# A change to a kernel

A Trainium2 kernel in raw Bass. Each change is traced through the code before it is run; then its result is given, and at the end why.

## The inputs

From the reference program:

~~~python
D_MODEL = 1024
BATCH = 1
SEQ = 128
DEPTH = 4
DEC_BATCH = 1
DEC_SEQ = 128
PAST_LEN = 128
GRID_W = 64
N_MIXERS = 3
N_DN = (DEPTH + 2) // 3
N_SC = (DEPTH + 1) // 3
N_NA = DEPTH // 3
N_DENSE = (DEPTH + 1) // 2
N_MOE = DEPTH // 2
DN_DK = 128
DN_DV = 128
DN_HEADS = D_MODEL // DN_DK
DN_CONV = 3
DN_CHUNK = 64
SC_CONV = 3
NA_HD = 64
NA_HEADS = D_MODEL // NA_HD
WIN_H = 8
WIN_W = 16
NA_QB = WIN_W
NA_KB = 2 * WIN_W
D_FF = 2816
N_EXPERTS = 8
TOP_K = 2
D_FF_EXPERT = 1408
EPS = 1e-6
NEG_INF = -1e30
kernel_name = "hybrid_diffusion_trunk_step"
~~~

The reference program's inputs, by name, type and shape:

~~~text
x_prompt: float32 [1, 128, 1024]
x_sample: float32 [1, 128, 1024]
state_dn: float32 [1, 2, 2, 8, 128, 128]
cache_na_k: float32 [1, 1, 16, 128, 64]
cache_na_v: float32 [1, 1, 16, 128, 64]
c: float32 [1, 1024]
c_ctx: float32 [1024]
ada_w: float32 [4, 1024, 6144]
ada_b: float32 [4, 6144]
norm_mix: float32 [4, 1024]
norm_ffn: float32 [4, 1024]
dn_w_in: float32 [2, 1024, 4096]
dn_w_ab: float32 [2, 1024, 32]
dn_conv: float32 [2, 3, 3072]
dn_a_log: float32 [2, 2, 8]
dn_dt_bias: float32 [2, 2, 8]
dn_norm: float32 [2, 128]
dn_w_out: float32 [2, 1024, 1024]
sc_w_in: float32 [1, 1024, 3072]
sc_conv: float32 [1, 3, 1024]
sc_w_out: float32 [1, 1024, 1024]
na_w_qkv: float32 [1, 1024, 3072]
na_q_norm: float32 [1, 64]
na_k_norm: float32 [1, 64]
na_rpb: float32 [1, 16, 15, 31]
na_w_out: float32 [1, 1024, 1024]
ff_w_gu: float32 [2, 1024, 5632]
ff_w_down: float32 [2, 2816, 1024]
moe_router: float32 [2, 1024, 8]
moe_w_gu: float32 [2, 8, 1024, 2816]
moe_w_down: float32 [2, 8, 1408, 1024]
~~~

## The kernel

This version passes the check below. Parts that the changes do not touch are left out, as marked.

~~~python
from contextlib import ExitStack
import numpy as np
import concourse.bass as bass
from concourse import mybir
ALU = mybir.AluOpType
ACT = mybir.ActivationFunctionType
AX = mybir.AxisListType
F32 = mybir.dt.float32
P = 128
DM = 1024
KC = DM // P
T = 128
NT = 2 * T
DEPTH = 4
H = 8
# ... lines 16 to 34 left out
KIND = ["dn", "sc", "na", "dn"]
C_ID, C_ONE, C_TF, C_TB, C_BLK, C_NAM, C_IDC, C_LEV = 0, 128, 256, 384, 512, 640, 768, 832
# ... lines 37 to 60 left out
            x = C_LEV + (2 * l + d) * HB
            c[:, x:x + HB] = m[1 - d if l == 0 else d]
    c[:, C_RK:C_RK + NE * NE] = (np.arange(NE)[:, None] > np.arange(NE)[None, :]).reshape(-1)
    return c
N_IN = {"dn": 16, "sc": 12, "na": 12}
ADA_K, ADA_T = KC, 3
ADA_N = ADA_K * ADA_T
EARLY, GATES, CORE, NA_IN, NA_GATES = 8, 16, 48, 8, 16
def sequence(l):
# ... lines 70 to 76 stand in the diff
        for i, u in enumerate(units):
            mixed.append(u)
            if 1 <= i <= NA_IN:
                mixed.append(late[i - 1])
        units = mixed + late[NA_IN:]
    return units + [("out", i) for i in range(4)]
class Plan:
    def __init__(self):
        self.first, self.slot, self.before, self.arrived = [], [], [], []
        self.scratch, self.scratch_before, self.moe_slot, self.moe_before = {}, {}, {}, {}
        self.ada = {}
        holder, landed, ptr, held, k = [None] * SLOTS, [0] * SLOTS, 0, [], 0
        def add(n, dmas):
            nonlocal ptr
            for _ in range(n):
# ... lines 92 to 99 left out
        for l in range(DEPTH):
            f = {"in": {}, "out": {}}
            if KIND[l] != "sc":
# ... lines 103 to 106 left out
                self.scratch_before[l] = ("moe" if any(k == "moe" for k, _ in kinds) else
                                          max([m for _, m in kinds], default=None))
# ... lines 109 to 125 left out
PLAN = Plan()
DN_LAYERS = [l for l in range(DEPTH) if KIND[l] == "dn"]
def trunk(nc, a, outs):
    y_p, y_s, new_dn, new_k, new_v = outs
    with ExitStack() as ctx:
        def sb(name, shape):
            return ctx.enter_context(nc.sbuf_tensor(name, shape, F32))
        def sem(name):
            return ctx.enter_context(nc.semaphore(name))
        ring = sb("ring", [P, SLOTS, SLOT])
        xT = sb("xT", [P, KC, NT])
        hT = sb("hT", [P, KC, NT])
# ... lines 138 to 145 left out
        wab = sb("wab", [P, KC, 32])
        rout = sb("rout", [P, KC, NE])
        arow = sb("arow", [P, 32])
        sm = sb("sm", [P, 24, 32])
        ps = ctx.enter_context(nc.psum_tensor("ps", [P, 8, 512], F32))
        y_rows = nc.dram_tensor("y_rows", (RND * P, DM), F32, kind="Internal").ap()
        rpad = nc.dram_tensor("rpb_rows", (NH * 3, GRID_W * 127), F32, kind="Internal").ap()
        ident = cst[:, C_ID:C_ID + P]
        ones = cst[:, C_ONE:C_ONE + P]
        tri = [cst[:, C_TF:C_TF + P], cst[:, C_TB:C_TB + P]]
# ... lines 156 to 178 left out
        mixT = wk(0, KC, NT)
# ... lines 180 to 209 left out
        qT, kT, zT = wk(W1, KC, NT), wk(W2, KC, NT), wk(W3, KC, NT)
        vtok = wk(W4, H, 2, P)
        ktok = hT[:, 0:4, :].rearrange("p a b -> p (a b)").rearrange("p (h n) -> p h n", h=H)
# ... lines 213 to 215 left out
        slot_in = [sem(f"slot_in{i}") for i in range(SLOTS)]
        consts_in, x_in, par_in, c_in = sem("consts_in"), sem("x_in"), sem("par_in"), sem("c_in")
        small_in = sem("small_in")
        s0_in, ctx_in, rpb_in, rpb_rows, bias_in = (sem("s0_in"), sem("ctx_in"), sem("rpb_in"),
                                                    sem("rpb_rows"), sem("bias_in"))
        state_out = [sem("state_out0"), sem("state_out1")]
        kv_out, y_out = sem("kv_out"), sem("y_out")
        unit_done = sem("unit_done")
        p_pro, p_ss, p_gu, p_ab, p_at = (sem("p_" + n) for n in ("pro", "ss", "gu", "ab", "at"))
        d_ae, d_ar = sem("d_ae"), sem("d_ar")
        p_l2, p_vt, p_kt, p_ct, p_fin = (sem("p_" + n) for n in ("l2", "vt", "kt", "ct", "fin"))
        p_kk, p_w, p_ut, p_y, p_z, p_tz, p_o = (
            sem("p_" + n) for n in ("kk", "w", "ut", "y", "z", "tz", "o"))
        p_s, p_pt, p_av = sem("p_s"), sem("p_pt"), sem("p_av")
# ... lines 230 to 235 stand in the diff
        a_chain, a_pro, a_sq, a_rs, a_h, a_pj, a_sl, a_silu, a_l2sq, a_l2n, a_l2r, a_gate = (
            sem("a_" + n) for n in ("chain", "pro", "sq", "rs", "h", "pj", "sl", "silu", "l2sq", "l2n", "l2r", "gate"))
        a_dec, a_qe, a_ut, a_y, a_z, a_o = (sem("a_" + n) for n in ("dec", "qe", "ut", "y", "z", "o"))
        a_cp, a_exp, a_pt, a_mix = (sem("a_" + n) for n in ("cp", "exp", "pt", "mix"))
        o_z, filled = sem("o_z"), sem("filled")
        moe_in = [sem(f"moe_in{x}") for x in range(SLOTS)]
        moe = {n: sem(f"m_{n}") for n in
             ("p_gu", "p_tr", "p_dn", "p_ga", "p_ht", "p_rt", "p_yt", "p_gd", "p_td",
              "a_silu", "a_at", "a_y", "a_xg", "a_ht", "a_lg", "a_lo", "a_sd", "a_td",
              "d_act", "d_y", "d_g", "d_xg", "d_ht", "d_sel", "d_np", "d_lg", "d_idx", "d_yt", "d_ad", "y_out", "o_all", "o_but",
# ... lines 246 to 252 stand in the diff
        MIX0 = {0: 0, 1: 4, 3: 8}
        SMALL = {0: 48, 1: 64, 3: 112}
        FFN0 = {0: 0, 2: 22}
        FB = [0, 1, 7]
        GU_FREE = {0: 1, 1: 2, 4: 3, 5: 4, 2: 5, 3: 6, 6: 5, 7: 6}
        DN_FREE = {8: 2, 9: 3, 10: 4}
        GATE, UP, GATE_D, UP_D = [0, 4, 6], [1, 5, 7], 2, 3
        PG, PU = [0, 2, 0], [1, 3, 1]
# ... lines 261 to 265 left out
        def spread(pairs, x, n):
            at = n * pairs + x
            return (at + 1) * CORE // (n * H // 2) > at * CORE // (n * H // 2)
        def ps4(b):
            return ps[:, b, :].rearrange("p (c n) -> p c n", c=4)
        def sv(i, *dims):
            n = int(np.prod(dims))
            v = sm[:, i, 0:n]
            if len(dims) == 1:
                return v
            names = "abcd"[:len(dims)]
            return v.rearrange("p (%s) -> p %s" % (" ".join(names), " ".join(names)),
                               **dict(zip(names, dims)))
        DTB, EXPA, U_, BCP, MAX0, AU, EX, LN1, EB, G_, B1, BETA, GC, TG, EG, KD, NEG_EG, BKD = range(18)
# ... lines 280 to 291 left out
        def ROWS512(l, core=False):
            if KIND[l] == "na":
                return scratch(l, 4096, 512)
            return hT[:, 4:6, :].rearrange("p k n -> p (k n)") if core else scratch(l, 4608, 512)
        def CB(l, b): return scratch(l, 520 * b, 2, 2, 130)
        def CY(l, b): return scratch(l, 1040 + 512 * b, 2, NT)
        def SQ(l, b): return scratch(l, (7168 if KIND[l] == "na" else 2560) + 512 * b, 512)
        def RS(l, b): return scratch(l, (8192 if KIND[l] == "na" else 3584) + 512 * b, 512)
# ... lines 300 to 303 left out
        def pair(t, w):
            return t[:, 2 * w:2 * w + 2, :].rearrange("p c n -> p (c n)")
        block = ctx.enter_context(nc.Block())
        @block.sync
        def _(sp):
# ... lines 309 to 316 left out
            def free(kind, m):
# ... lines 318 to 322 left out
                elif kind == "unit":
                    sp.wait_ge(unit_done, m + 1)
# ... lines 325 to 348 left out
            for l in range(DEPTH):
# ... lines 350 to 388 left out
                if l % 2 == 0:
# ... lines 390 to 392 left out
                    with sp.Fori(1, DFF // DFE) as it:
                        for j in range(SLOTS):
                            sp.wait_ge(unit_done, it * SLOTS + (n0 + j - SLOTS + 1))
# ... lines 396 to 419 left out
        def _(po):
# ... lines 421 to 435 left out
            def dn_small(j):
                po.dma_start(wab[:], a["dn_w_ab"][j].rearrange("(k p) n -> p k n", p=P)).then_inc(small_in, 16)
                po.dma_start(arow[0:1, 0:16], a["dn_a_log"][j:j + 1].rearrange("o d h -> o (d h)")) \
                    .then_inc(small_in, 16)
                po.dma_start(arow[0:1, 16:32], a["dn_dt_bias"][j:j + 1].rearrange("o d h -> o (d h)")) \
                    .then_inc(small_in, 16)
            def dn_states(l):
                i, j = DN_LAYERS.index(l), l // 3
                if isinstance(PLAN.scratch_before[l], int):
                    po.wait_ge(unit_done, PLAN.scratch_before[l] + 1)
# ... lines 446 to 448 left out
                for h in range(H):
                    po.wait_ge(a_o, H * i + h + 1)
# ... lines 451 to 484 left out
            po.dma_start(rpad.rearrange("r (c u) -> r c u", u=127),
                         rpb_sb[0:48, None, :].to_broadcast([48, GRID_W, 127])).then_inc(rpb_rows, 16)
            dn_states(0)
            po.dma_start(rout[:], a["moe_router"][0].rearrange("(k p) n -> p k n", p=P)).then_inc(small_in, 16)
# ... lines 489 to 501 left out
            po.wait_ge(d_vt, VT0[2] + 2)
# ... lines 503 to 510 left out
            po.dma_start(rout[:], a["moe_router"][1].rearrange("(k p) n -> p k n", p=P)).then_inc(small_in, 16)
            experts(3)
            for out in state_out:
                po.wait_ge(out, 8 * H * len(DN_LAYERS))
        @block.tensor
        def _(pe):
            def mm(out, lhsT, rhs, start=True, stop=True, **kw):
                return pe.matmul(out, lhsT, rhs, start=start, stop=stop, **kw)
# ... lines 519 to 522 left out
            for b in range(4):
                for k in range(2):
                    for g in range(2):
                        c = 2 * b + k
                        ins = pe.transpose(ps[:, 2 + b, (2 * k + g) * P:(2 * k + g + 1) * P],
                                           xtok[:, g, c * P:(c + 1) * P], ident)
                ins.then_inc(p_pro, 1)
            pe.wait_ge(c_in, 32)
            pe.transpose(ps[:, 1, 0:16], prow[0:16, 8, :], ident[0:16, 0:16]).then_inc(p_pro, 1)
            ada_next, ada_turned = [0], [0]
            def ada_turn(tr, buf):
                t = ada_turned[0]
                ada_turned[0] += 1
                pe.wait_ge(d_ae, t + 1)
                for c in range(4):
                    ins = pe.transpose(ps[:, tr, c * P:(c + 1) * P], buf[:, c * P:(c + 1) * P], ident)
                ins.then_inc(p_at, 1)
            def ada(acc, tr, buf):
                i = ada_next[0]
                ada_next[0] += 1
                n, k = PLAN.ada[i], i % ADA_K
                if k == 0 and ada_turned[0] < i // ADA_K:
                    ada_turn(tr, buf)
                arrive(n)
                for q in range(4):
                    ins = mm(ps[32 * q:32 * q + 2, acc, :], csil[:, :, k],
                             ring[:, PLAN.slot[n], 512 * q:512 * q + 512], k == 0, k == ADA_K - 1)
                ins.then_inc(unit_done, 1)
            def norm(s):
                for k in range(KC):
                    if k % 2 == 0:
                        pe.wait_ge(a_sq, 4 * s + k // 2 + 1)
                    ins = mm(ps[:, 7, 0:NT], ones, hT[:, k, :], k == 0, k == KC - 1)
# ... lines 556 to 562 stand in the diff
                    for k in range(KC):
                        if s is not None and c == 0:
                            pe.wait_ge(d_h, 8 * s + k + 1)
# ... lines 566 to 571 stand in the diff
                for i in range(4):
                    if i >= 2:
                        pe.wait_ge(d_x, 8 * l + i - 1)
                    project(PLAN.first[l]["out"][i], i % 2, mixT)
            def sums(l, w, src_bank, mat):
                pe.wait_ge(a_l2sq, L20[l] + w + 1)
                if w >= 2:
                    pe.wait_ge(a_l2n, L20[l] + w - 1)
                mm(ps[:, src_bank, :], mat, SQ(l, w % 2)).then_inc(p_l2, 1)
# ... lines 581 to 623 stand in the diff
                    for d in range(2):
                        for g in range(2):
                            yield 2 * d + g, d, g
                def cols(b, c):
                    return ps[:, b, c * P:(c + 1) * P]
                def s_kk(h, p, hd, X, Y, Z):
                    if hd % H < 2:
                        pe.wait_ge(d_gate, 3 * i + 3)
                    if h >= 2:
                        pe.wait_ge(a_o, hd - 1)
                    for c, d, g in combos():
                        k = (2 * d + g) * H + h
                        mm(cols(X, c), sv(G_, 32)[:, k:k + 1].to_broadcast([P, P]), tri[d])
                    for g in range(2):
                        q, kk = qT[:, h, g * P:(g + 1) * P], kT[:, h, g * P:(g + 1) * P]
                        mm(cols(Y, g), kk, kk)
                        mm(cols(Y, 2 + g), kk, q)
                    for d in range(2):
                        ins = mm(cols(Z, d), kT[:, h, P:NT], S0(l)[:, d, h, :])
# ... lines 643 to 660 left out
                    def f(h, p, hd, X, Y, Z):
                        pe.wait_ge(a_ut, nth(hd, lev - 1, LEV))
                        for c, r in blocks():
                            ins = mm(ps[r, X, HB * c:HB * c + HB], AT(l, p)[r, c, r], UT(l, p)[r, 0, c, :])
                        ins.then_inc(p_w, 1)
                    return f
                def s_ut(lev):
                    def f(h, p, hd, X, Y, Z):
                        pe.wait_ge(d_m, nth(hd, lev - 1, LEV - 1))
                        last = lev == LEV - 1
                        if not last:
                            for c, r in blocks():
                                mm(utps(Y, 0, c, r), UT(l, p)[r, 1, c, :], MW(l, p)[r, c, :], False, False,
                                   skip_group_check=True)
                        for c, r in blocks():
                            ins = mm(utps(Y, 1, c, r), MW(l, p)[r, c, :], UT(l, p)[r, 1, c, :], False, last,
                                     skip_group_check=True)
                        ins.then_inc(p_ut, 1)
# ... lines 679 to 726 left out
            def shortconv(l):
                u = PLAN.first[l]["in"]
                for n in range(12):
                    j, part = n // 3, n % 3
                    if n >= 2:
# ... lines 732 to 734 left out
                        else:
                            pe.wait_ge(a_pj, PJ0[l] + 2 * (m // 3) + m % 3 + 1)
                    project(u[n], n % 2, hT, 2 * l if n == 0 else None)
                pe.wait_ge(d_mix, MIX0[l] + 4)
            def attention(l):
                u = PLAN.first[l]["in"]
                for w in range(12):
                    if w >= 2:
                        pe.wait_ge(a_pj, PJ0[l] + w - 1)
# ... lines 744 to 753 left out
                pe.wait_ge(a_pj, PJ0[l] + 12)
                for m in range(4):
                    if m >= 2:
                        pe.wait_ge(d_vt, VT0[l] + m - 1)
# ... lines 758 to 762 left out
                pe.wait_ge(d_ar, ada_turned[0])
# ... lines 764 to 768 left out
                pe.wait_ge(d_vt, VT0[l] + 4)
                pe.wait_ge(d_l2, L20[l] + 8)
# ... lines 771 to 776 left out
                pe.wait_ge(d_ar, ada_turned[0])
# ... lines 778 to 817 left out
            def experts(l):
                s, i, q0 = 2 * l + 1, l // 2, done[0]
                mm(ps[:, 1, 0:P], ones, tri[0])
                pe.wait_ge(small_in, SMALL[l] + (16 if l == 3 else 0))
# ... lines 822 to 836 left out
                mm(ps[:, 3, 8:16], ones, sel[:, 0, :], False, True, skip_group_check=True).then_inc(moe["p_rt"], 1)
                mm(ps[:, 0, 0:8], ones, sel[:, 0, :], True, False)
                mm(ps[:, 0, 0:8], ones, sel[:, 1, :], False, True).then_inc(moe["p_rt"], 1)
# ... lines 840 to 998 left out
            def ffn(l):
# ... lines 1000 to 1015 left out
                def down(it, j, start=False, stop=False):
# ... lines 1017 to 1021 left out
                    return ins.then_inc(unit_done, 1)
# ... lines 1023 to 1056 left out
        def _(act):
            chained = [0]
            def link(ins):
                chained[0] += 1
                ins.then_inc(a_chain, 1)
                act.wait_ge(a_chain, chained[0])
            def f(out, in_, fn, **kw):
                return act.activation(out, in_, fn, **kw)
# ... lines 1065 to 1067 left out
            f(csil[:].rearrange("p g k -> p (g k)"), sv(LG, 16), ACT.Silu).then_inc(a_pro, 1)
            def norm(s):
                act.preload_act_table_set("natural_log_exp_and_others")
                for b in range(4):
# ... lines 1072 to 1075 left out
                    f(hT[:, 2 * b:2 * b + 2, :], xT[:, 2 * b:2 * b + 2, :], ACT.Square).then_inc(a_sq, 1)
# ... lines 1077 to 1080 left out
                for k in range(KC):
                    act.wait_ge(d_nx, 4 * s + k // 2 + 1)
                    f(hT[:, k, P:NT], mixT[:, k, P:NT], ACT.Identity, scale=gscs[:, l, m, k, 1:2],
                      bias=mods[:, l, 24 * m + k, 1:2]).then_inc(a_h, 1)
            def groups(l, srcs, w0, scale, ready):
                n = len(srcs)
                def square(w):
                    ready(w)
                    if w >= 2:
                        act.wait_ge(p_l2, L20[l] + w0 + w - 1)
                    f(SQ(l, (w0 + w) % 2), srcs[w], ACT.Square).then_inc(a_l2sq, 1)
                act.preload_act_table_set("natural_log_exp_and_others")
                square(0)
                for w in range(n):
                    if w + 1 < n:
                        square(w + 1)
                    v = w0 + w
                    act.wait_ge(p_l2, L20[l] + v + 1)
                    if v >= 2:
                        act.wait_ge(d_l2, L20[l] + v - 1)
                    f(RS(l, v % 2), ps[:, 2 + v % 2, :], ACT.Ln, scale=scale, bias=eps[:, 0:1]).then_inc(a_l2n, 1)
                    act.wait_ge(a_l2n, L20[l] + v + 1)
                    f(RS(l, v % 2), RS(l, v % 2), ACT.Exp, scale=-0.5).then_inc(a_l2r, 1)
            def deltanet(l):
                i = DN_LAYERS.index(l)
# ... lines 1106 to 1136 stand in the diff
                    act.wait_ge(p_kk, hd + 1)
                    act.wait_ge(d_dec, hd + 1)
                    f(flat(TT(l, p)), flat(TT(l, p)), ACT.Exp).then_inc(a_dec, 1)
                    f(QE(l, p), ps4(X)[:, 1:4:2, :], ACT.Exp).then_inc(a_qe, 1)
                def s_ut(lev):
                    def g(h, p, hd, X, Y):
                        act.wait_ge(p_ut, nth(hd, lev, LEV))
                        first = 256 if lev == LEV - 1 else 0
                        last = 256 if lev == 0 else 512
                        f(UT(l, p).rearrange("p u c n -> p (u c n)")[:, first:last], ps[:, Y, first:last],
                          ACT.Copy).then_inc(a_ut, 1)
                    return g
                def s_y(h, p, hd, X, Y):
                    act.wait_ge(p_y, hd + 1)
                    f(flat(MM(l, p)), ps[:, X, :], ACT.Copy).then_inc(a_y, 1)
                def s_z(h, p, hd, X, Y):
                    act.wait_ge(p_z, hd + 1)
                    f(TT(l, p)[HB:P, 0:2, :], ps4(Y)[HB:P, 0:2, :], ACT.Copy, scale=-1.0)
                    f(TT(l, p)[0:HB, 2:4, :], ps4(Y)[0:HB, 2:4, :], ACT.Copy, scale=-1.0).then_inc(a_z, 1)
                def s_o(h, p, hd, X, Y):
# ... lines 1157 to 1159 left out
                    f(mixT[:, h, :], ps[:, Y, 0:NT], ACT.Copy)
                    f(flat(STG(l, p)), ps[:, Y, NT:2 * NT], ACT.Copy).then_inc(a_o, 1)
                steps = [s_qe] + [s_ut(x) for x in range(LEV)] + [s_y, s_z, s_o]
                for h0 in range(0, H, 2):
                    for step in steps:
                        for p in range(2):
                            step(h0 + p, p, H * i + h0 + p, 2 + 2 * p, 3 + 2 * p)
                groups(l, [pair(mixT, m) for m in range(4)], 8, 1.0 / P,
                       lambda w: act.wait_ge(a_o, H * (i + 1)) if w == 0 else None)
            def shortconv(l):
                u = PLAN.first[l]["in"]
                for j in range(4):
                    if j >= 2:
                        act.wait_ge(d_mix, MIX0[l] + j - 1)
                    for part, t in ((0, sc_b), (1, sc_c)):
                        act.wait_ge(unit_done, u[3 * j + part] + 1)
                        f(t[:, j % 2].rearrange("p c n -> p (c n)"), ps[:, (3 * j + part) % 2, :],
                          ACT.Copy).then_inc(a_pj, 1)
            def attention(l):
                u = PLAN.first[l]["in"]
                dest = [pair(t, w) for t in (qT, kT, mixT) for w in range(4)]
                for w in range(12):
                    act.wait_ge(unit_done, u[w] + 1)
                    f(dest[w], ps[:, w % 2, :], ACT.Copy).then_inc(a_pj, 1)
                groups(l, [pair(qT, w) for w in range(4)] + [pair(kT, w) for w in range(4)], 0, 1.0 / HD,
                       lambda w: act.wait_ge(a_pj, PJ0[l] + 12) if w == 0 else None)
# ... lines 1186 to 1202 left out
                def after(j):
                    p = j % 2
                    act.wait_ge(p_pt, j + 1)
                    f(PT(p)[:, 0, :], ps[:, 4, 0:384], ACT.Copy).then_inc(a_pt, 1)
                    act.wait_ge(p_av, j + 1)
                    f(mixT[:, j, :], ps[:, 6 + p, 0:NT], ACT.Copy).then_inc(a_mix, 1)
# ... lines 1209 to 1215 left out
            def experts(l):
# ... lines 1217 to 1219 left out
                for m in range(0, 4, 2):
                    act.wait_ge(moe["p_ht"], 4 * i + m + 1)
                    f(h_tok[:, m // 2, 0:512], ps[:, 4 + m, :], ACT.Copy).then_inc(moe["a_ht"], 1)
                def tokens(q):
                    act.wait_ge(moe["p_ga"], q * 2 + (2 * i + 1))
                    f(xg[:, 0:4, :].rearrange("p k n -> p (k n)"), ps[:, 7, :], ACT.Copy).then_inc(moe["a_xg"], 1)
                def gated(q, s, first):
# ... lines 1227 to 1230 left out
                    f(mg_s[:, 0:DW], ps[:, PG[s], 0:DW], ACT.Silu).then_inc(moe["a_silu"], 1)
                def turned(q, s, first):
# ... lines 1233 to 1235 left out
                    f(ma_T[:, s, 0:2 * P + CAP], ps[:, 6, 0:2 * P + CAP], ACT.Copy).then_inc(moe["a_at"], 1)
                def output(q):
                    act.wait_ge(moe["p_dn"], q * 4 + 4)
                    act.wait_ge(moe["y_out"], q * 64 + 64)
                    f(y_w[:, 0:512], ps[:, 4, :], ACT.Copy).then_inc(moe["a_y"], 1)
# ... lines 1241 to 1266 left out
                def gated_wide(q, s):
# ... lines 1268 to 1272 left out
                    f(mg_s, ps[:, PG[s], 0:GW], ACT.Silu).then_inc(moe["a_silu"], 1)
                def turned_wide(q, s):
                    act.wait_ge(moe["p_tr"], q * 3 + (s + 1))
                    act.wait_ge(moe["p_dn"], q * 4)
                    f(ma_T[:, s, :], ps[:, 6, 0:GW], ACT.Copy).then_inc(moe["a_at"], 1)
                def wide(r):
# ... lines 1279 to 1284 left out
                    f(mg_s[:, 0:DW], ps[:, 7, 0:DW], ACT.Silu).then_inc(moe["a_sd"], 1)
# ... lines 1286 to 1289 left out
                    f(ma_Td, ps[:, 6, 0:DW], ACT.Copy).then_inc(moe["a_td"], 1)
# ... lines 1291 to 1308 left out
                for g in range(2):
                    ins = f(y_lo[:, g, :], y_lo[:, g, :], ACT.Copy, scale=w_hi_lo[:, g, 1:2])
                ins.then_inc(moe["a_lo"], 1)
            def ffn(l):
                c0 = FFN0[l]
                def unit(it, j, first):
# ... lines 1315 to 1317 left out
                    f(gate_s[:, j % 3, :], ps[:, FB[j % 3], 0:NT], ACT.Silu).then_inc(a_silu, 1)
# ... lines 1319 to 1327 left out
                (experts if l % 2 else ffn)(l)
        @block.vector
        def _(dve):
            chained = [0]
            def link(ins):
                chained[0] += 1
                ins.then_inc(d_chain, 1)
                dve.wait_ge(d_chain, chained[0])
            tt, ts, stt, cp = dve.tensor_tensor, dve.tensor_scalar, dve.scalar_tensor_tensor, dve.tensor_copy
            dve.memset(eps[:], EPS)
            dve.memset(ps[:, 0, :], 0.0)
            for b in range(4):
                dve.wait_ge(p_pro, b + 1)
                cp(pair(xT, b), ps[:, 2 + b, :]).then_inc(d_pro, 1)
            dve.wait_ge(p_pro, 5)
            cp(sv(LG, 16), ps[:, 1, 0:16]).then_inc(d_pro, 1)
            def parameters():
                dve.wait_ge(p_pro, 6)
                dve.wait_ge(consts_in, 16)
                for k, r in enumerate(ROWS):
                    ins = cp(par[:, k, 0:r], ps[:, 4 + k // 4, (k % 4) * P:(k % 4) * P + r])
                link(ins)
                link(ts(sv(GQ, 2)[:, 0:1], ones[:, 0:1], float(HD) ** -0.5, None, ALU.mult))
            ada_out, ada_in = [0], [0]
            def ada_rows(acc, buf):
                t = ada_out[0]
                ada_out[0] += 1
                dve.wait_ge(unit_done, PLAN.ada[ADA_K * (t + 1) - 1] + 1)
                cp(buf, ps[:, acc, :]).then_inc(d_ae, 1)
            def modulation(tr):
                i = ada_in[0]
                ada_in[0] += 1
                l, t = i // ADA_T, i % ADA_T
                dve.wait_ge(p_at, i + 1)
                new = mods[:, l, 16 * t:16 * t + 16, :].rearrange("p (q s) g -> p s q g", q=4)
                bias = par[:, l, 16 * t:16 * t + 16].rearrange("p (q s) -> p s q", q=4)[:, :, :, None]
                got = ps[:, tr, :].rearrange("p (s q r) -> p s q r", s=4, q=4)[:, :, :, 0:2]
                tt(new, got, bias.to_broadcast([P, 4, 4, 2]), ALU.add).then_inc(d_ar, 1)
                if t != 1:
                    m = t // 2
                    dve.wait_ge(d_ar, i + 1)
                    link(stt(gscs[:, l, m], mods[:, l, 24 * m + 8:24 * m + 16, :], 1.0,
                             par[:, l, 48 + 8 * m:56 + 8 * m, None].to_broadcast([P, KC, 2]), ALU.add, ALU.mult))
            def norm(s):
                m = s % 2
                def scaled(b):
                    tt(mixT[:, 2 * b:2 * b + 2, :], xT[:, 2 * b:2 * b + 2, :],
                       rstd[:, None, :].to_broadcast([P, 2, NT]), ALU.mult).then_inc(d_nx, 1)
                dve.wait_ge(a_rs, s + 1)
                scaled(0)
                for b in range(4):
# ... lines 1379 to 1381 left out
                    for k in (2 * b, 2 * b + 1):
                        ts(hT[:, k, 0:P], mixT[:, k, 0:P], gscs[:, s // 2, m, k, 0:1], mods[:, s // 2, 24 * m + k, 0:1],
                           ALU.mult, ALU.add).then_inc(d_h, 1)
            def residual(l, b, bank, col):
                for c in range(2):
                    for g in range(2):
                        k = 2 * b + c
                        ins = stt(xT[:, k, g * P:(g + 1) * P], ps[:, bank, c * NT + g * P:c * NT + (g + 1) * P],
                                  mods[:, l, col + k, g:g + 1], xT[:, k, g * P:(g + 1) * P], ALU.mult, ALU.add)
                ins.then_inc(d_x, 1)
            def out_proj(l):
                for i in range(4):
                    dve.wait_ge(unit_done, PLAN.first[l]["out"][i] + 1)
                    residual(l, i, i % 2, 16)
            def conv(ys, xs, ws):
                def v(t):
                    return t.rearrange("p (g n) -> p g n", g=2)
                for tap, first in ((1, True), (0, False), (2, False)):
                    for c in range(2):
                        x = xs[c][:, :, tap:tap + 128]
                        if first:
                            ins = ts(v(ys[c]), x, ws[c](tap), None, ALU.mult)
                        else:
                            ins = stt(v(ys[c]), x, ws[c](tap), v(ys[c]), ALU.mult, ALU.add)
                    if tap != 2:
                        link(ins)
# ... lines 1408 to 1413 stand in the diff
                    dve.memset(CB(l, b)[:, :, :, 0:1], 0.0)
                    ins = dve.memset(CB(l, b)[:, :, :, 129:130], 0.0)
                ins.then_inc(d_conv, 1)
                for w in range(12):
                    dve.wait_ge(a_pj, PJ0[l] + w + 1)
                    if w >= 2:
                        dve.wait_ge(a_sl, SL0[l] + w - 1)
                    b = w % 2
# ... lines 1422 to 1449 stand in the diff
                for g in range(2):
# ... lines 1451 to 1462 stand in the diff
                def col(k, d, g, h):
                    n = (2 * d + g) * H + h
                    return sv(k, 32)[:, n:n + 1]
                def every(k, n, h):
                    return sv(k, 4, H)[:, 0:4:4 // n, h:h + 1].to_broadcast([P, n, P])
                cap = cst[:, C_CAP:C_CAP + 2 * P].rearrange("p (d n) -> p d n", d=2)
                def four(t):
                    return t.rearrange("p (d g) n -> p d g n", d=2)
                def s_dec(h, p, hd, X, Y, Z):
                    dve.wait_ge(p_kk, hd + 1)
                    for d in range(2):
                        for g in range(2):
                            ins = stt(TT(l, p)[:, 2 * d + g, :], ps4(X)[:, 2 * d + g, :], col(GC, d, g, h), cap[:, d, :],
                                      ALU.subtract, ALU.min)
                    ins.then_inc(d_dec, 1)
                    for d in range(2):
                        ins = stt(R0(l, p)[:, d, :], ps[:, Z, d * P:(d + 1) * P], col(NEG_EG, d, 1, h),
                                  vtok[:, h, 1, :], ALU.mult, ALU.add)
                    ins.then_inc(d_r0, 1)
                def s_qd(h, p, hd, X, Y, Z):
                    dve.wait_ge(a_dec, hd + 1)
                    for d in range(2):
                        for g in range(2):
                            c = 2 * d + g
                            ins = stt(AT(l, p)[:, c, :], ps4(Y)[:, g, :], col(BETA, d, g, h), TT(l, p)[:, c, :],
# ... lines 1488 to 1499 left out
                    def f(h, p, hd, X, Y, Z):
                        dve.wait_ge(p_w, nth(hd, lev - 1, LEV - 1))
                        tt(four(MW(l, p)), ps[:, X, 0:4 * HB].rearrange("p (d g n) -> p d g n", d=2, g=2), level(lev),
                           ALU.mult).then_inc(d_m, 1)
                    return f
                def s_v(h, p, hd, X, Y, Z):
                    dve.wait_ge(p_tz, hd + 1)
                    tt(VS(l, p), ps4(X)[:, 0:4:2, :], every(BKD, 2, h), ALU.mult)
                    tt(MM(l, p), ps4(X), every(BETA, 4, h), ALU.mult).then_inc(d_v, 1)
# ... lines 1509 to 1527 left out
                for m in range(4):
                    dve.wait_ge(a_l2r, L20[l] + 8 + m + 1)
                    t = pair(mixT, m)
                    ins = stt(t, t, par[:, 4 + l, 72:73], RS(l, m % 2), ALU.mult, ALU.mult)
                    ins.then_inc(d_l2, 1)
                    dve.wait_ge(d_l2, L20[l] + 8 + m + 1)
                    tt(t, t, pair(zT, m), ALU.mult).then_inc(d_mix, 1)
            def shortconv(l):
# ... lines 1536 to 1540 left out
                for j in range(4):
                    b = j % 2
                    dve.wait_ge(a_pj, PJ0[l] + 2 * j + 2)
                    dve.wait_ge(unit_done, u[3 * j + 2] + 1)
# ... lines 1545 to 1551 left out
                    tt(mixT[:, 2 * j:2 * j + 2, :], sc_y[:, b], sc_b[:, b], ALU.mult).then_inc(d_mix, 1)
            def attention(l):
# ... lines 1554 to 1557 left out
                for m in range(2):
                    dve.wait_ge(p_ct, m + 1)
                    cp(kctxT[:, 4 * m:4 * m + 4, :].rearrange("p c n -> p (c n)"), ps[:, 6 + m, :]).then_inc(d_ct, 1)
                for m in range(4):
                    dve.wait_ge(p_vt, VT0[l] + m + 1)
                    cp(na_vtok[:, m // 2, 512 * (m % 2):512 * (m % 2) + 512], ps[:, 4 + m % 2, :]).then_inc(d_vt, 1)
                link(ts(sv(GQ, 2)[:, 1:2], par[:, 6, 0:1], sv(GQ, 2)[:, 0:1], None, ALU.mult))
                for w in range(8):
                    t = pair(qT if w < 4 else kT, w % 4)
                    dve.wait_ge(a_l2r, L20[l] + w + 1)
                    stt(t, t, sv(GQ, 2)[:, 1:2] if w < 4 else par[:, 6, 1:2], RS(l, w % 2),
                        ALU.mult, ALU.mult).then_inc(d_l2, 1)
# ... lines 1570 to 1574 left out
                for m in range(2):
                    dve.wait_ge(p_kt, KT0[l] + m + 1)
                    cp(ktok_na[:, 512 * m:512 * m + 512], ps[:, 4 + m, :]).then_inc(d_kt, 1)
                def local(j):
# ... lines 1579 to 1588 left out
                    ts(mx, mx, -1.0, None, ALU.mult).then_inc(d_max, 1)
# ... lines 1590 to 1600 left out
                for j in range(KC):
# ... lines 1602 to 1605 left out
                    cp(PT(j % 2)[:, 1, :], ps[:, 5, 0:384]).then_inc(d_pt, 1)
            done = [0]
            def routing(l):
# ... lines 1609 to 1625 left out
                ts(sel, sel, float(TOP_K), None, ALU.is_lt).then_inc(moe["d_sel"], 1)
                dve.wait_ge(moe["d_sel"], i + 1)
                tt(e, lg, mx[:, 0:2, None].to_broadcast([P, 2, NE]), ALU.subtract).then_inc(moe["d_lg"], 1)
# ... lines 1629 to 1643 left out
                for m in range(1, 4, 2):
                    dve.wait_ge(moe["p_ht"], 4 * i + m + 1)
                    cp(h_tok[:, m // 2, 512:1024], ps[:, 4 + m, :]).then_inc(moe["d_ht"], 1)
            def overflow(l):
# ... lines 1648 to 1690 left out
                ts(rounds, mx[:, 1:2], 1.0, None, ALU.add).then_inc(moe["d_np"], 1)
# ... lines 1692 to 1700 left out
            def chosen_rows(l):
# ... lines 1702 to 1718 left out
                ts(rows_at, hi_lo, -1.0, None, ALU.add).then_inc(moe["d_idx"], 1)
            def experts(l):
# ... lines 1721 to 1729 left out
                def tokens(q):
                    dve.wait_ge(moe["p_ga"], q * 2 + (2 * i + 2))
                    cp(xg[:, 4:8, :].rearrange("p k n -> p (k n)"), ps[:, 2, :]).then_inc(moe["d_xg"], 1)
                def output(q):
                    dve.wait_ge(moe["p_dn"], q * 4 + 4)
                    dve.wait_ge(moe["y_out"], q * 64 + 64)
                    cp(y_e[:, 2, :], ps[:, 5, 0:QUARTER]).then_inc(moe["d_y"], 1)
                def output_wide(q):
                    dve.wait_ge(moe["p_dn"], q * 4 + 4)
                    dve.wait_ge(moe["y_out"], q * 64 + 64)
                    cp(y_w[:, 512:1024], ps[:, 5, :]).then_inc(moe["d_y"], 1)
# ... lines 1741 to 1798 left out
            def ffn(l):
                c0, revs = FFN0[l], DFF // DFE
                def unit(it, j, first):
                    dve.wait_ge(a_silu, it * SLOTS + (c0 + j + 1))
                    if not first or j >= 3:
                        dve.wait_ge(unit_done, it * SLOTS + (PLAN.first[l]["ffn"] + j - last_in(j) + 1))
# ... lines 1805 to 1811 left out
                dve.wait_ge(unit_done, PLAN.first[l]["ffn"] + SLOTS * revs)
# ... lines 1813 to 1824 left out
            for m in range(4):
                dve.wait_ge(p_fin, m + 1)
                cp(xtok[:, m // 2, 512 * (m % 2):512 * (m % 2) + 512], ps[:, [0, 1, 6, 7][m], :]).then_inc(d_fin, 1)
# ... lines 1828 to 1845 left out
~~~

## The check

Each version is built for the chip and then run in the instruction-level simulator with its race detector on. The run must end, and the outputs must be finite and agree with the reference within bounds. A version can fail by a data race, a semaphore race, a deadlock, NaN or inf, wrong values, a read of memory that it has not written, or a refusal by the build. The simulator fills memory that was never written with NaN and refuses most reads of bytes that still belong to an earlier tile. The race detector takes semaphore waits and drains, with what follows from them, as order. Queue order serves between TensorE's matmuls and transposes, except in the row-tile case below; on another engine it does not order a compute instruction's write after an earlier compute instruction's read, whatever the distance. It also counts as data races, when nothing orders them, two engines on one PSUM bank and 32-partition quadrant, reads included; two matmuls from different row tiles of one tiling mode into one bank and quadrant; and two Pool instructions in which different Q7 cores both read or both write the same 16 partitions, the cores being counted from each operand's start partition. A wait on an engine's compute instruction covers its earlier compute instructions. Most reads of SBUF or PSUM bytes last written under another tensor's name are refused, padding included.

## Change 1, to the kernel above

~~~diff
--- before.py
+++ after.py
@@ -70,7 +70,8 @@
     ada = [("ada", x) for x in range(ADA_N * DEPTH)]
     units = [("in", i) for i in range(N_IN[KIND[l]])]
     if l == 0:
-        units = ada[:EARLY] + units + ada[EARLY:EARLY + GATES + CORE]
+        mixed = [u for pair in zip(units, ada[EARLY:EARLY + GATES]) for u in pair]
+        units = ada[:EARLY] + mixed + ada[EARLY + GATES:EARLY + GATES + CORE]
     if KIND[l] == "na":
         late = ada[EARLY + GATES + CORE:]
         mixed = []
@@ -230,6 +231,7 @@
         d_chain, d_pro, d_x, d_h, d_prod, d_act, d_mix, d_conv, d_l2, d_vt, d_kt, d_ct = (
             sem("d_" + n) for n in ("chain", "pro", "x", "h", "prod", "act", "mix", "conv", "l2",
                                     "vt", "kt", "ct"))
+        d_z = sem("d_z")
         d_gate, d_fin, d_nx = sem("d_gate"), sem("d_fin"), sem("d_nx")
         d_dec, d_qd, d_m, d_r0, d_v = (sem("d_" + n) for n in ("dec", "qd", "m", "r0", "v"))
         d_loc, d_max, d_p, d_pt = (sem("d_" + n) for n in ("loc", "max", "p", "pt"))
@@ -246,7 +248,7 @@
               "lo_in", "hi_in0", "hi_in1")}
         ctx.enter_context(nc.allow_non_contiguous_dma("weight panels and small parameters"))
         PE_STEPS, AT_STEP = 16, [0, 1, 3, 5, 7, 9, 11, 14]
-        PJ0 = {0: 0, 1: 16, 2: 24, 3: 36}
+        PJ0 = {0: 0, 1: 12, 2: 20, 3: 32}
         SL0 = {0: 0, 3: 12}
         L20 = {0: 0, 2: 12, 3: 20}
         VT0, KT0 = {0: 0, 2: 4, 3: 8}, {0: 0, 2: 2, 3: 4}
@@ -556,7 +558,7 @@
                 ins.then_inc(p_ss, 1)
                 for _ in range(6):
                     mm(ps[:, 6, 0:2 * P], ident, cst[:, C_TF:C_TF + 2 * P])
-            def project(n, b, rhs, s=None):
+            def project(n, b, rhs, s=None, between=None):
                 arrive(n)
                 w = ring[:, PLAN.slot[n], 0:KC * 256].rearrange("p (k n) -> p k n", k=KC)
                 for c in range(2):
@@ -566,6 +568,8 @@
                             pe.wait_ge(a_h, 8 * s + k + 1)
                         ins = mm(ps[:, b, c * NT:(c + 1) * NT], w[:, k, c * P:(c + 1) * P], rhs[:, k, :],
                                  k == 0, k == KC - 1)
+                    if c == 0 and between:
+                        between()
                 ins.then_inc(unit_done, 1)
             def out_proj(l):
                 pe.wait_ge(d_ar, ada_turned[0])
@@ -581,43 +585,65 @@
             def deltanet(l):
                 i = DN_LAYERS.index(l)
                 u = PLAN.first[l]["in"]
-                for w in range(16):
-                    if w >= 2:
-                        pe.wait_ge(a_pj, PJ0[l] + w - 1)
-                    project(u[w], w % 2, hT, 2 * l if w == 0 else None)
-                pe.wait_ge(small_in, SMALL[l])
-                for g in range(2):
-                    for k in range(KC):
-                        mm(ps[:, 6, 32 * g:32 * g + 32], hT[:, k, g * P:(g + 1) * P], wab[:, k, :],
-                           k == 0, k == KC - 1)
-                mm(ps[:, 6, 64:96], ones[0:1, :], arow[0:1, :]).then_inc(p_ab, 1)
-                pe.wait_ge(a_sl, SL0[l] + 12)
-                for m in range(4):
+                def gates_in():
+                    pe.wait_ge(small_in, SMALL[l])
+                    for g in range(2):
+                        for k in range(KC):
+                            mm(ps[:, 6, 32 * g:32 * g + 32], hT[:, k, g * P:(g + 1) * P], wab[:, k, :],
+                               k == 0, k == KC - 1)
+                    mm(ps[:, 6, 64:96], ones[0:1, :], arow[0:1, :]).then_inc(p_ab, 1)
+                def v_turned(m):
+                    pe.wait_ge(a_sl, SL0[l] + 12)
                     if m >= 2:
                         pe.wait_ge(d_vt, VT0[l] + m - 1)
                     for c in range(4):
                         h, g = 2 * m + c // 2, c % 2
-                        ins = pe.transpose(ps[:, 4 + m % 2, c * P:(c + 1) * P],
-                                           mixT[:, h, g * P:(g + 1) * P], ident)
+                        ins = pe.transpose(ps[:, 4 + m % 2, c * P:(c + 1) * P], mixT[:, h, g * P:(g + 1) * P], ident)
                     ins.then_inc(p_vt, 1)
-                pe.wait_ge(a_pj, PJ0[l] + 16)
-                for w in range(8):
-                    sums(l, w, 2 + w % 2, ones)
+                def gates_sums():
+                    pe.wait_ge(d_gate, 3 * i + 2)
                     if l == 0:
-                        for _ in range(GATES // 8):
-                            ada(0, 1, ROWS512(l))
-                if l == 0:
-                    ada_turn(1, ROWS512(l))
-                pe.wait_ge(d_vt, VT0[l] + 4)
-                pe.wait_ge(d_l2, L20[l] + 8)
-                for m in range(2):
+                        pe.wait_ge(d_ar, ada_turned[0])
+                    for d in range(2):
+                        mm(ps[:, 6, 16 * d:16 * d + 16], tri[d], sv(G_, 32)[:, 16 * d:16 * d + 16])
+                    mm(ps[:, 6, 32:64], ones, sv(G_, 32)).then_inc(p_ab, 1)
+                def k_turned(m):
+                    pe.wait_ge(d_vt, VT0[l] + 4)
+                    pe.wait_ge(d_l2, L20[l] + 6 + 2 * m)
                     for c in range(4):
                         ins = pe.transpose(ps[:, 4 + m, c * P:(c + 1) * P], kT[:, 4 * m + c, 0:P], ident)
                     ins.then_inc(p_kt, 1)
-                pe.wait_ge(d_gate, 3 * i + 2)
-                for d in range(2):
-                    mm(ps[:, 7, 16 * d:16 * d + 16], tri[d], sv(G_, 32)[:, 16 * d:16 * d + 16])
-                mm(ps[:, 7, 32:64], ones, sv(G_, 32)).then_inc(p_ab, 1)
+                def l2(*ws):
+                    for w in ws:
+                        sums(l, w, 2 + w % 2, ones)
+                halves = {13: (1,), 14: (4,), 15: (7,)}
+                for w in range(16):
+                    if 2 <= w < 14:
+                        pe.wait_ge(a_pj, PJ0[l] + w - 1)
+                    elif w >= 14:
+                        pe.wait_ge(d_z, 4 * i + w - 13)
+                    project(u[w], w % 2, hT, 2 * l if w == 0 else None,
+                            (lambda w=w: l2(*halves[w])) if w in halves else None)
+                    if l == 0:
+                        ada(7, 6, ROWS512(l))
+                    if w == 1:
+                        gates_in()
+                    elif w == 12:
+                        v_turned(0)
+                        v_turned(1)
+                        l2(0)
+                    elif w == 13:
+                        v_turned(2)
+                        v_turned(3)
+                        l2(2, 3)
+                    elif w == 14:
+                        gates_sums()
+                        l2(5, 6)
+                if l == 0:
+                    ada_turn(7, ROWS512(l))
+                k_turned(0)
+                k_turned(1)
+                pe.wait_ge(d_ar, ada_turned[0])
                 pe.wait_ge(s0_in, 32 * (i + 1))
                 pe.wait_ge(d_kt, KT0[l] + 2)
                 def combos():
@@ -1106,31 +1132,33 @@
                 u = PLAN.first[l]["in"]
                 dest = [pair(t, w) for t in (qT, kT, mixT) for w in range(4)]
                 act.wait_ge(d_conv, 13 * i + 1)
-                for w in range(17):
-                    if w < 16:
+                for w in range(13):
+                    if w < 12:
                         act.wait_ge(unit_done, u[w] + 1)
-                        if w < 12:
-                            if w >= 2:
-                                act.wait_ge(d_conv, 13 * i + w)
-                            f(CB(l, w % 2).rearrange("p c g n -> p (c g) n")[:, :, 1:129], ps4(w % 2),
-                              ACT.Copy).then_inc(a_pj, 1)
-                        else:
-                            f(pair(zT, w - 12), ps[:, w % 2, :], ACT.Silu).then_inc(a_pj, 1)
+                        if w >= 2:
+                            act.wait_ge(d_conv, 13 * i + w)
+                        f(CB(l, w % 2).rearrange("p c g n -> p (c g) n")[:, :, 1:129], ps4(w % 2),
+                          ACT.Copy).then_inc(a_pj, 1)
                     if 1 <= w <= 12:
                         act.wait_ge(d_conv, 13 * i + w + 1)
                         f(dest[w - 1], CY(l, (w - 1) % 2).rearrange("p c n -> p (c n)"), ACT.Silu) \
                             .then_inc(a_sl, 1)
-                groups(l, [pair(qT, w) for w in range(4)] + [pair(kT, w) for w in range(4)], 0, 1.0,
-                       lambda w: act.wait_ge(a_sl, SL0[l] + 12) if w == 0 else None)
+                act.preload_act_table_set("natural_log_exp_and_others")
                 act.wait_ge(d_gate, 3 * i + 1)
                 f(sv(EXPA, 16), sv(DTB, 32)[:, 0:16], ACT.Exp)
                 f(sv(EB, 32), sv(BCP, 32), ACT.Exp, scale=-1.0)
                 link(f(sv(AU, 32), sv(U_, 32), ACT.Abs))
                 link(f(sv(EX, 32), sv(AU, 32), ACT.Exp, scale=-1.0))
                 f(sv(LN1, 32), sv(EX, 32), ACT.Ln, bias=ones[:, 0:1]).then_inc(a_gate, 1)
+                groups(l, [pair(qT, w) for w in range(4)] + [pair(kT, w) for w in range(4)], 0, 1.0,
+                       lambda w: act.wait_ge(a_sl, SL0[l] + 12) if w == 0 else None)
                 act.wait_ge(d_gate, 3 * i + 3)
                 f(sv(EG, 32), sv(GC, 32), ACT.Exp)
                 f(sv(KD, 32), sv(TG, 32), ACT.Exp).then_inc(a_gate, 1)
+                for m in range(4):
+                    act.wait_ge(d_z, 4 * i + m + 1)
+                    f(pair(zT, m), pair(zT, m), ACT.Silu)
+                act.preload_act_table_set("natural_log_exp_and_others")
                 def flat(t):
                     return t.rearrange("p c n -> p (c n)")
                 def s_qe(h, p, hd, X, Y):
@@ -1408,6 +1436,14 @@
                 return ins
             def deltanet(l):
                 i = DN_LAYERS.index(l)
+                def gates_in():
+                    dve.wait_ge(p_ab, 2 * i + 1)
+                    ab = ps[:, 6, 0:64].rearrange("p (g d k h) -> p d g k h", g=2, d=2, k=2)
+                    link(cp(sv(DTB, 32), ps[:, 6, 64:96]))
+                    dtb = sv(DTB, 32)[:, 16:32].rearrange("p (d h) -> p d h", d=2)
+                    link(tt(sv(U_, 2, 2, H), ab[:, :, :, 0, :], dtb[:, :, None, :].to_broadcast([P, 2, 2, H]), ALU.add))
+                    cp(sv(BCP, 2, 2, H), ab[:, :, :, 1, :])
+                    ts(sv(MAX0, 32), sv(U_, 32), 0.0, None, ALU.max).then_inc(d_gate, 1)
                 if isinstance(PLAN.scratch_before[l], int):
                     dve.wait_ge(unit_done, PLAN.scratch_before[l] + 1)
                 for b in range(2):
@@ -1422,28 +1458,28 @@
                     conv([CY(l, b)[:, c, :] for c in range(2)], [CB(l, b)[:, c] for c in range(2)],
                           [lambda tap, n=2 * w + c: par[:, 4 + l, 24 * tap + n:24 * tap + n + 1]
                            for c in range(2)]).then_inc(d_conv, 1)
-                dve.wait_ge(p_ab, 2 * i + 1)
-                ab = ps[:, 6, 0:64].rearrange("p (g d k h) -> p d g k h", g=2, d=2, k=2)
-                link(cp(sv(DTB, 32), ps[:, 6, 64:96]))
-                dtb = sv(DTB, 32)[:, 16:32].rearrange("p (d h) -> p d h", d=2)
-                link(tt(sv(U_, 2, 2, H), ab[:, :, :, 0, :], dtb[:, :, None, :].to_broadcast([P, 2, 2, H]), ALU.add))
-                cp(sv(BCP, 2, 2, H), ab[:, :, :, 1, :])
-                ts(sv(MAX0, 32), sv(U_, 32), 0.0, None, ALU.max).then_inc(d_gate, 1)
+                    if w == 2:
+                        gates_in()
+                    if l == 0 and w == 7:
+                        ada_rows(7, ROWS512(l))
+                    if l == 0 and w == 8:
+                        modulation(6)
                 dve.wait_ge(rpb_rows, 16)
-                for m in range(4):
+                def v_turned(m):
                     dve.wait_ge(p_vt, VT0[l] + m + 1)
                     cp(vtok[:, 2 * m:2 * m + 2].rearrange("p h g n -> p (h g n)"), ps[:, 4 + m % 2, :]).then_inc(d_vt, 1)
-                for w in range(8):
-                    t = pair(qT if w < 4 else kT, w % 4)
-                    dve.wait_ge(a_l2r, L20[l] + w + 1)
-                    stt(t, t, float(P) ** -0.5 if w < 4 else 1.0, RS(l, w % 2), ALU.mult, ALU.mult).then_inc(d_l2, 1)
-                    if l == 0:
-                        if w == 4:
-                            modulation(1)
-                        if w in (3, 7):
-                            ada_rows(0, ROWS512(l))
-                if l == 0:
-                    modulation(1)
+                def z_out(m):
+                    dve.wait_ge(unit_done, PLAN.first[l]["in"][12 + m] + 1)
+                    cp(pair(zT, m), ps[:, m % 2, :]).then_inc(d_z, 1)
+                def l2(*ws):
+                    for w in ws:
+                        t = pair(qT if w < 4 else kT, w % 4)
+                        dve.wait_ge(a_l2r, L20[l] + w + 1)
+                        stt(t, t, float(P) ** -0.5 if w < 4 else 1.0, RS(l, w % 2), ALU.mult, ALU.mult) \
+                            .then_inc(d_l2, 1)
+                z_out(0)
+                v_turned(0)
+                v_turned(1)
                 dve.wait_ge(a_gate, 2 * i + 1)
                 link(tt(sv(B1, 32), sv(MAX0, 32), sv(LN1, 32), ALU.add))
                 expa = sv(EXPA, 16).rearrange("p (d h) -> p d h", d=2)
@@ -1451,12 +1487,23 @@
                     stt(sv(G_, 2, 2, H)[:, :, g, :], sv(B1, 2, 2, H)[:, :, g, :], -1.0, expa, ALU.mult, ALU.mult)
                 link(ts(sv(EB, 32), sv(EB, 32), 1.0, None, ALU.add))
                 dve.reciprocal(sv(BETA, 32), sv(EB, 32)).then_inc(d_gate, 1)
+                l2(0, 1)
+                z_out(1)
+                v_turned(2)
+                v_turned(3)
+                l2(2, 3, 4)
+                z_out(2)
+                dve.wait_ge(p_ab, 2 * i + 2)
+                link(cp(sv(GC, 32), ps[:, 6, 0:32]))
+                tt(sv(TG, 32), ps[:, 6, 32:64], sv(GC, 32), ALU.subtract).then_inc(d_gate, 1)
+                l2(5, 6, 7)
+                z_out(3)
+                if l == 0:
+                    ada_rows(7, ROWS512(l))
+                    modulation(7)
                 for m in range(2):
                     dve.wait_ge(p_kt, KT0[l] + m + 1)
                     cp(ktok[:, 4 * m:4 * m + 4].rearrange("p h n -> p (h n)"), ps[:, 4 + m, :]).then_inc(d_kt, 1)
-                dve.wait_ge(p_ab, 2 * i + 2)
-                link(cp(sv(GC, 32), ps[:, 7, 0:32]))
-                tt(sv(TG, 32), ps[:, 7, 32:64], sv(GC, 32), ALU.subtract).then_inc(d_gate, 1)
                 dve.wait_ge(a_gate, 2 * i + 2)
                 ts(sv(NEG_EG, 32), sv(EG, 32), -1.0, None, ALU.mult)
                 link(tt(sv(BKD, 32), sv(BETA, 32), sv(KD, 32), ALU.mult))
~~~

### Trace

1. Hunks in order.
- `sequence`: layer 0 interleaves its 16 "in" units with ada units 8..23.
- New semaphore `d_z`. `PJ0` becomes 0, 12, 20, 32.
- `project` gains `between`, run after column half c=0.
- PE `deltanet`: gates, V transposes, l2 sums and gate sums move between projections. The ada accumulator goes from bank 0 to bank 7, its transposes from bank 1 to banks 6 and 7, and the gate sums from bank 7 to bank 6.
- ACT `deltanet`: z is no longer evacuated with Silu; gate work precedes `groups`; Silu runs in place on `zT` after `d_z`.
- DVE `deltanet`: `gates_in` at w=2, `ada_rows(7, ...)` at w=7, `modulation(6)` at w=8, `z_out` copies, and a last `ada_rows(7, ...)` with `modulation(7)`.

2. Do the unit numbers match the issue order? `zip(units, ada[EARLY:EARLY + GATES])` gives in0, ada8, in1, ada9, up to in15, ada23. PE calls `project(u[w], ...)` and then `ada(7, 6, ...)` once per w. Both orders have 16 pairs, so `unit_done` counts agree.

3. Counts of `a_pj`: ACT now increments 12 times in a DN layer, 8 in shortconv and 12 in attention. The bases are 0, 12, 20, 32, which match. `d_conv` keeps one memset plus 12 convs per layer, 13 in all. `d_z` has four per layer, with base 4i.

4. Can the interleaved l2 chain deadlock?
- First trips: ACT squares 0 and 1 before it needs `p_l2` 1. PE issues sum 0 after w=12 and sum 1 inside projection 13. Ln 0 and Ln 1 need no `d_l2`.
- Middle: sums 2 and 3 need `a_l2n` 1 and 2 and `a_l2sq` 3 and 4. Ln 2 needs `d_l2` 1, which `l2(0, 1)` on DVE gives. Sum 4 sits in projection 14, behind `d_z` 1, given by `z_out(0)`. DVE `l2(2, 3, 4)` therefore waits only on PE work not behind it.
- Last: `gates_sums` needs `d_gate` 3i+2, set before `l2(0, 1)`. Projection 15 needs `d_z` 2, set before `l2(2, 3, 4)`. Sum 7 needs `a_l2n` 6, where Ln 5 needs `d_l2` 4. The chain ends without a cycle.

5. Is the earlier `gates_in` ordered? PE waits `small_in` for 48 in layer 0, and `dn_small` holds three DMAs of 16. Its layer-0 placement on the Pool queue is left out. DVE reads bank 6 after `p_ab` 2i+1. The first transpose to bank 6 comes at w=8, where i=16 has k=0. Taking the prologue to have turned ada 0..7, as norm 0 needs, `ada_turn` waits `d_ae` 2. DVE increments that at its w=7, after its w=2 reads. `gates_sums` waits `d_ar` for `ada_turned[0]`, so `modulation(6)` has read bank 6.

6. Does bank 7 race with norm? Norm writes `ps[:, 7, 0:NT]`, and ACT reads it on the way to `a_rs`. Projection 0 waits `d_h`, which DVE produces after `a_rs`, and ada 8 follows projection 0. No race appears there. The second accumulation, i=16, starts after `ada_turn` has waited `d_ae` 2, so the copy out of bank 7 is complete.

7. Who writes all the bytes that DVE copies out of bank 7? The copy is `cp(buf, ps[:, acc, :]).then_inc(d_ae, 1)`: 128 partitions by 512 columns. The producing matmuls write only `ps[32 * q:32 * q + 2, acc, :]`, with q in 0..3, which is partitions 0,1, 32,33, 64,65, 96,97. The other 120 partitions need another writer.

For the old accumulator, that writer is `dve.memset(ps[:, 0, :], 0.0)` at the top of the vector block. It names bank 0, and the diff adds no memset for bank 7.

8. Does anything else fill bank 7 before DVE's w=7 in layer 0?
- Norm's `mm(ps[:, 7, 0:NT], ones, hT[:, k, :], ...)` covers all partitions, but only columns 0..255.
- The dummy matmuls go to bank 6, columns 0..255.
- The prologue transposes of x use `ps[:, 2 + b, ...]`, banks 2..5; the conditioning row uses bank 1. `parameters` reads `ps[:, 4 + k // 4, ...]`. With rows up to index 7 used by layer code, banks 4 and 5 are those shown.
- Projections 0..7 use banks 0 and 1; `gates_in` uses bank 6, columns 0..95.
- l2 sums and V transposes come after w=12.

So columns 256..511 of bank 7 on partitions such as 2..31 have no printed writer. Matmuls do not help by marking bits: the Trainium skill says that on inactive partitions of a written quadrant the bit is set and the data is untouched. Lines 519 to 522 are left out; no printed line shows a write of bank 7 there.

9. Does the consumer ignore those rows? `modulation` takes `[:, :, :, 0:2]` of each 32-wide group, so only the eight valid rows would be used. That selection comes after the DVE copy has read the whole bank and PE has transposed the whole buffer. The first faulty access is `ada_rows(7, ROWS512(l))` at w=7, reading NaN filler in 120 partitions by 256 columns. It is a read of memory the kernel never wrote.

10. Remaining places. `z_out` reads banks 0 and 1 after `unit_done`; later core work is behind `d_kt`, issued after `z_out(3)`. ACT's Silu on `zT` waits `d_z`, and DVE's later multiply waits a later ACT increment, `a_l2r`. `k_turned(0)` needs `d_l2` 6, that is kT pairs 0 and 1, which hold its four heads. `ROWS512(0)` is written at w=7, before `dve.wait_ge(rpb_rows, 16)`; where `rpb_sb` lies is left out, so nothing is concluded.

11. Weighing: semaphore chains and counts close. The unwritten half of bank 7 is met on every schedule, in layer 0, at the first `ada_rows` with bank 7. The forecast is a refused or flagged read of never-written PSUM; the nearest alternative is the same bytes being reported as NaN on the way.

Verdict before the run: it reads memory that it has not written, or goes out of bounds (chance of passing: 9 in 100).

### Result

The version read memory that it had not written, or went out of bounds.

~~~text
RuntimeError: Attempt to read data for psum tensor ps (id: 1) accessed memory that's partially uninitialized
~~~

## Trying a fix

Steps 7 and 8 found this fault. `psum tensor ps` "partially uninitialized" fits `cp(buf, ps[:, acc, :])` with `acc` 7: all 512 columns are read, while only bank 0 is zeroed. The message names neither bank nor instruction. A repair must initialise bank 7 before norm 0.

~~~diff
--- before.py
+++ after.py
@@ -1365,4 +1365,5 @@
             dve.memset(eps[:], EPS)
             dve.memset(ps[:, 0, :], 0.0)
+            dve.memset(ps[:, 7, :], 0.0)
             for b in range(4):
                 dve.wait_ge(p_pro, b + 1)
~~~

The new memset writes every byte that `ada_rows(7, ...)` copies. It precedes the `d_pro` increments, which likely gate ACT's first squares and so norm 0's use of bank 7. No count or space total changes. The risks are a left-out early write to bank 7 in lines 519 to 522, and `rpb_sb` overlapping `ROWS512(0)`, written before the `rpb_rows` wait. Neither is visible, so passing is more likely than not. Chance of passing: 83 in 100.

The patched version passed the check.

The pass confirms that zeroing bank 7 before its first use removes the read of unwritten PSUM, and that the check finds no second fault behind it; the patched version was not run on a chip. The patch cures the fault and gives up no part of the change. The word "must" in the try was too strict: the columns that norm leaves alone, 256 to 511, only had to be written before ada 8 starts to accumulate in bank 7, and a copy that read only the written partitions would also have avoided the read. That `d_pro` gates ACT's first squares was a guess at left-out lines, as were the two named risks; the run met no fault from either.

## Why change 1 failed

The rule, no read of memory never written, comes from the check. Before the change, `dve.memset(ps[:, 0, :], 0.0)` filled the accumulator's bank. On a chip the copy would fetch whatever those bytes hold: by the Trainium skill's PSUM page, 0.0 in the first kernel of a fresh process, and otherwise what an earlier kernel left. `modulation` keeps only `[:, :, :, 0:2]`, so finite leftovers vanish; whether NaN leftovers would spread through the transpose is not settled here.

The trace in hindsight. The deciding steps are 7 and 8, and both hold. Step 8 rested partly on left-out lines 519 to 522 and on inferred banks for the parameter transposes; the error fits its conclusion. Step 5 took the prologue's eight ada units as turned before norm 0, and step 10 left the place of `rpb_sb` open. The patched version's pass, with only the memset added, indicates that the checker finds no fault in these, nor in the l2 chain of step 4.

To carry over. When an accumulator moves to another PSUM bank and its matmuls write only a few partitions while the copy out reads all of them, check which write fills the remaining partitions and columns of the new bank, such as a memset that still names the old one.
